# A change to a kernel

A Trainium2 kernel in raw Bass. Each change is traced through the code before it is run; then its result is given, and at the end why.

## The inputs

From the reference program:

~~~python
D_MODEL = 1024
BATCH = 1
SEQ = 256
DEPTH = 2
GRID_W = 64
CTX_LEN = 256
N_MIXERS = 2
GLA_HEADS = 4
GLA_DK = D_MODEL // 2
GLA_DV = D_MODEL
GLA_DK_HEAD = GLA_DK // GLA_HEADS
GLA_DV_HEAD = GLA_DV // GLA_HEADS
GLA_LOW_RANK = 16
GLA_GATE_NORM = 16.0
GLA_CHUNK = 64
ROPE_BASE = 10000.0
NA_HEADS = 16
NA_HEAD_DIM = D_MODEL // NA_HEADS
NA_KH = 8
NA_KW = 16
D_FF = 2816
CONV_W = 3
EPS = 1e-6
DEPTH_2 = 1
N_META = 16
D_MIX = D_MODEL
D_HYENA = D_MIX // 2
D_HGRN = D_MIX - D_HYENA
HYENA_ORDER = 2
SHORT_CONV = 3
FILTER_EMB = 33
FILTER_BANDS = (FILTER_EMB - 1) // 2
FILTER_HIDDEN = 64
DECAY_TARGET = 1e-2
FAST_DECAY_PCT = 0.3
SLOW_DECAY_PCT = 1.5
HGRN_HEAD_DIM = 128
HGRN_HEADS = D_HGRN // HGRN_HEAD_DIM
CHUNK = 64
N_GROUPS = 8
EXPERTS_PER_GROUP = 8
N_EXPERTS = N_GROUPS * EXPERTS_PER_GROUP
TOP_K = 2
D_EXPERT = D_MODEL // 2
MOE_BLOCK = 128
D_HYENA_PROJ = (HYENA_ORDER + 1) * D_HYENA
D_HGRN_PROJ = 5 * D_HGRN
D_IN_PROJ = D_HYENA_PROJ + D_HGRN_PROJ
def setup_inputs(seed=0):
    out = dict(first_inputs(seed))
    for name, value in second_inputs(seed + 1).items():
        if name != "x":
            out[name + "_2"] = value
    return out
def setup_inputs(seed=0):
    import zlib
    import numpy as np
    out = dict(_drawn_inputs(seed))
    spreads = {}
    factors = {'norm1_g': 3.395,
     'norm2_g': 3.411,
     'ffn_conv_b': 3.646,
     'gla_a_b': 3.18,
     'gla_norm_g': 5.121,
     'na_rpb': 7.567,
     'conv_b_2': 2.674,
     'filt_freq_2': 6.135,
     'hyena_norm_2': 5.34,
     'lb_fwd_2': 8.0,
     'lb_bwd_2': 8.0,
     'hgrn_norm_2': 6.954,
     'norm_mix_2': 3.166,
     'norm_ffn_2': 4.088,
     'norm_final_2': 5.642}
    for name, (base, spread) in spreads.items():
        noise = np.random.default_rng([zlib.crc32(name.encode()), seed]).standard_normal(out[name].shape)
        drawn = base * np.exp(spread * noise) if base else spread * noise
        out[name] = __import__('jax').numpy.asarray(drawn.astype(out[name].dtype))
    for name, factor in factors.items():
        out[name] = (out[name] * factor).astype(out[name].dtype)
    return out
~~~

## The kernel

This version passes the check below. Parts that the changes do not touch are left out, as marked.

~~~python
from contextlib import ExitStack
import numpy as np
import concourse.bass as bass
from concourse import mybir
F32 = mybir.dt.float32
F32R = mybir.dt.float32r
I32 = mybir.dt.int32
U32 = mybir.dt.uint32
ALU = mybir.AluOpType
ACT = mybir.ActivationFunctionType
AX_X = mybir.AxisListType.X
P = 128
D = 1024
DC = D // P
# ... lines 15 to 18 left out
HEADS = 4
CH = 64
# ... lines 21 to 26 left out
HY = 512
HC = HY // P
EMB, HID = 33, 64
NE, NG, EPG = 64, 8, 8
DE = 512
# ... lines 32 to 34 left out
GE = P // 32
NGRP = NE // GE
EXTRA = (2 * NT - 1) // WIN
MIDDLE = NGRP // 2
KEY = 512
NSLOT = 8
# ... lines 41 to 50 left out
DFT_N = 512 + TAIL_M
COLS = [("c2", 2 * DC), ("n1", 2 * DC), ("n2", 2 * DC), ("fin", DC), ("ada_b2", 2 * 96),
        ("fcw", 2 * 3 * FC), ("fcb", 2 * FC), ("gab", 2 * HEADS), ("gng", 2),
        ("cw2", 3 * 12), ("cb2", 12), ("skip", 2 * HC), ("hyn", HC), ("lb", 16), ("hgn", HEADS),
# ... lines 55 to 63 left out
KR = {"desc": (0, 8), "eio": (8, NE), "iota": (8 + NE, P)}
KR_N = 8 + NE + P
ADA_N = 6 * D // 512
# ... lines 67 to 69 left out
def first_block_slabs():
    out = []
    def add(kind, layer, index, kc, w, free, slot, after=None):
        out.append((kind, layer, index, kc, w, free, slot, after))
    def wide(kind, slots, frees, order=None):
        for s, f in enumerate(frees):
            add(kind, 0, order[s] if order else s, DC, 512, f, slots[s])
    for g in range(ADA_EARLY):
        add("ada_w", 0, g, DC, 512, ("ada_mm", g + 1), g)
    wide("gla_w_in", [0, 1, 2, 3, 0, 1], [("gla_qk_mm", 4), ("gla_qk_mm", 8), ("gla_v_mm", 8), ("gla_v_mm", 16), ("gla_r_mm", 8), ("gla_r_mm", 16)])
    for g in range(ADA_EARLY, 2 * ADA_N):
        i = g - ADA_EARLY
        add("ada_w", g // ADA_N, g % ADA_N, DC, 512, ("ada_mm", g + 1), i % 3, ("gla_r_mm", 16) if i == 2 else None)
    wide("gla_w_out", [2, 0], [("proj_mm", 4), ("proj_mm", 8)])
    turn = [0]
    def slot():
        turn[0] += 1
        return (1, 3, 2, 0)[(turn[0] - 1) % 4]
    def ffn(l):
        for j in range(FC // 2):
            add("ffn_w_in", l, j, DC, 512, ("ffn_in_mm", 44 * l + 4 * j + 4), slot(), ("gla_y_tr", HEADS) if l == 0 and j == 1 else None)
        for m in range(DC):
            add("ffn_w_out", l, m, FC, P, ("ffn_out_mm", 8 * l + m + 1), slot())
    def cycled(kind, frees, order=None):
        wide(kind, [slot() for _ in frees], frees, order)
    ffn(0)
    cycled("na_w_qkv", [("na_q_mm", 4), ("na_q_mm", 8), ("na_k_mm", 4), ("na_k_mm", 8), ("na_v_mm", 8), ("na_v_mm", 16)])
    cycled("na_w_out", [("proj_mm", 12), ("proj_mm", 16)])
    ffn(1)
    cycled("w_in_2", [("hy_mm", 4), ("hy_mm", 8), ("hy_mm", 12), ("hg_mm", 4), ("hg_mm", 8), ("hg_mm", 12), ("hg_v_mm", 6), ("hg_v_mm", 10)],
           [0, 1, 2, 4, 5, 3, 6, 7])
    cycled("w_out_2", [("proj_mm", 19), ("proj_mm", 20)])
    return out
def build(nc, d, out):
    ctx = ExitStack()
    with ctx:
        def sb(name, shape, dt=F32):
            return ctx.enter_context(nc.sbuf_tensor("s_" + name, shape, dt))
        def sb_both(name, shape):
            with nc.sbuf_tensor("s_" + name, shape, F32) as plain:
                pass
            return plain, sb(name + "_r", shape, F32R)
        class Sems(dict):
            def __missing__(self, name):
                self[name] = ctx.enter_context(nc.semaphore(name))
                return self[name]
# ... lines 116 to 122 stand in the diff
        rstd = sb("rstd", [P, TT])
        cols = sb("cols", [P, NCOL])
        ka = sb("ka", [P, KA_N])
        ones = sb("ones", [P, 4, P])
        one1 = sb("one1", [P, P])
        eps = sb("eps", [P, 1])
        g12 = sb("g12", [P, DC])
        meta = ones[:, 1, :].rearrange("p (c n) -> p c n", n=N_META)
        meta_sq = ones[:, 2, :].rearrange("p (c n) -> p c n", n=N_META)
        mod = sb("mod", [P, 2, 48, 2])
        modA = sb("modA", [P, 2, 2, DC, 2])
        AW = (nc.sbuf_bytes_remaining // 4 if not callable(nc.sbuf_bytes_remaining) else nc.sbuf_bytes_remaining() // 4) - 64
        arena, arena_r = sb_both("arena", [P, AW])
        def carve(start=0, tensor=None, limit=None):
            at = [start]
            flat = arena if tensor is None else tensor
            def take(*shape):
# ... lines 140 to 142 left out
                assert at[0] <= (limit or AW), (at[0], AW)
# ... lines 144 to 159 left out
        g_qk, g_v = t(8, TT), t(4, D)
# ... lines 161 to 168 left out
        assert t.at[0] + DC * 48 <= AW
# ... lines 170 to 172 left out
        g_w_hi = [tr(DC, 256) for _ in range(2)] + [ring_r[2][:, 2048 * k:2048 * k + 2048].rearrange("p (c n) -> p c n", n=256) for k in range(2)]
# ... lines 174 to 176 left out
        g_r = ring[3][:, :].rearrange("p (t n) -> p t n", n=D)
# ... lines 178 to 189 left out
        assert f_at + DC * TT <= w_at and f_at - 4 * TT + (FC - DC) * TT <= w_at - 320
# ... lines 191 to 207 left out
        n_q, n_k, n_v, n_bias, n_s01 = t(DC, NT), t(DC, TT), t(4, D), t(4, TT), t(2, TT)
        assert t.at[0] <= f_at
# ... lines 210 to 212 left out
        assert t.at[0] <= w_at
# ... lines 214 to 216 left out
        hflat = hT[:, :, :].rearrange("p a b -> p (a b)")
        xflat = xT[:, :, :].rearrange("p a b -> p (a b)")
        zT = xflat[:, 0:DC * NT].rearrange("p (a b) -> p a b", b=NT)
        h2T = hflat[:, 0:DC * T2].rearrange("p (a b) -> p a b", b=T2)
        w_dft = xflat[:, DC * T2:DC * T2 + 3 * DFT_N].rearrange("p (a b) -> p a b", b=DFT_N)
        w_inv = hflat[:, DC * T2:DC * T2 + 5 * T2].rearrange("p (a b) -> p a b", b=T2)
# ... lines 223 to 225 left out
        q_q, q_k, q_lf, q_g, q_v = t(HEADS, T2), t(2 * HEADS, T2), t(2 * HEADS, T2), t(2, HY), t(3, HY)
# ... lines 227 to 229 left out
        assert t.at[0] <= q_at + DC * T2
# ... lines 231 to 235 left out
        assert t0.at[0] <= DC * T2
        f_a, f_h, f_z, f_w12, f_k = t(T2), t(T2), t(T2), t(2, HID), t(T2)
        assert t.at[0] <= w_at
# ... lines 239 to 246 left out
        u_tok, yf = t(3, HY), t(6, HY)
        t = carve()
        r_lg, r_t1, r_t2 = t(2, NG + NE), t(2, NE), t(2, NE)
        r_sm, r_oh, r_M = t(20, 2), t(6, 16), t(3, 2, NE)
        r_cnt, r_key, r_gate, r_kg, r_kx = t(7, NE), t(2, 2), t(2, 2), t(2, 2), t(2, 2)
        r_off, r_tab, r_cur, r_T = t(EXTRA), t(EXTRA + 1), t(1), t(4, P)
        assert t.at[0] <= DC * T2
        t = carve(DC * T2)
        z_tok, r_h2 = t(2, D), t(2, D)
        e_xw, y_at = t(2, DC, P), t.at[0]
        y_g = t(2, D)
# ... lines 258 to 261 left out
        slot_at = [t.at[0], t.at[0] + 4096]
        t = carve(t.at[0] + 2 * 4096)
        kr, wr, gains = t(KR_N), t(DC, NG + NE), t(2, D)
        def slot(n):
            return ring[n][:, :]
        slabs = first_block_slabs()
        place, place_r, landed, free, owner, count = [], [], [], [], {}, {}
        slot_of = [x[6] for x in slabs]
        for n, (_, _, _, kc, w, f, s, after) in enumerate(slabs):
            count[s] = count.get(s, 0) + 16
            place.append(slot(s)[:, 0:kc * w].rearrange("p (c n) -> p c n", n=w))
            place_r.append(ring_r[s][:, 0:kc * w].rearrange("p (c n) -> p c n", n=w))
            landed.append((f"slab_in{s}", count[s]))
            free.append(after or owner.get(s))
            owner[s] = f
        FIRST = {}
        n = 0
        for name, k in (("ada", ADA_EARLY), ("gla", 6), ("ada_late", 2 * ADA_N - ADA_EARLY), ("gla_out", 2), ("ffn0", FC // 2), ("ffn0_out", DC),
                        ("na", 6), ("na_out", 2), ("ffn1", FC // 2), ("ffn1_out", DC), ("in2", 8), ("out2", 2)):
            FIRST[name] = n
            n += k
        assert n == len(slabs)
        def in_slab(l, j):
            return FIRST[f"ffn{l}"] + j
        def ada_slab(g):
            return FIRST["ada"] + g if g < ADA_EARLY else FIRST["ada_late"] + g - ADA_EARLY
        spec_slab, out2_slab = FIRST["in2"] + 6, FIRST["out2"]
        spec_ring, out2_ring = [slot_of[spec_slab + i] for i in range(2)], [slot_of[out2_slab + i] for i in range(2)]
# ... lines 290 to 301 stand in the diff
        GLA_AHEAD = 5
        g_scan = kg[:, KG["scan"][0]:KG["scan"][0] + TT]
        G_ORDER = [[4, 5, 6, 7, 0, 1, 2, 3], [7, 6, 5, 4, 3, 2, 1, 0]]
        def g_u(i, c):
            return pb[2 + c % 2][:, 256 * (i % 4 // 2):256 * (i % 4 // 2) + 256]
        def block32(x, late):
            return x.rearrange("p (c n) -> p c n", n=CH)[:, :, CH // 2 * late:CH // 2 * late + CH // 2]
        A_CONV = 2 * FC
        H_TILES = [(N_META, 128), (N_META + 128, 128), (0, N_META)]
        A_CUM, A_DECAY, A_DECAYED, A_ATT, A_KD, A_U, A_STATE, A_O, A_EV, A_GATE = 8, 56, 32, 8, 8, 16, 56, 4, 24, 16
        H_U = [{0: (4, 1), 1: (5, 0), 2: (4, 2)}, {2: (4, 3), 3: (5, 1), 1: (5, 2)}]
        H_FROM = [{0: 0, 1: 1, 2: 2, 3: 3}, {2: 4, 1: 5, 0: 6}]
        HY_BANKS = [((0, 1, 2), ((3, 4), (5, 6), (3, 4)), (0, 1, 2, 7)), ((4, 5, 6), ((0, 1), (2, 3), (0, 1)), (4, 5, 6, 7))]
        def main1(x):
            return x[:, N_META:T2]
        def main(x):
            return x[:, :, N_META:T2]
        norms = {}
# ... lines 320 to 323 left out
            norms[name] = (seen[0], seen[1])
            seen[0] += chunks
            seen[1] += 1
        norm_plan("n1_0", DC)
        for name in ("n2_0", "n1_1", "n2_1", "fin"):
            norm_plan(name, DC)
        norm_plan("hyena", HC)
        def sq_sum(name):
            o = AW - W_HALF if name in ("n2_0", "n2_1") else AW - W_OUT - TT
            return arena[:, o:o + TT]
        @block.sync
        def _(sp):
            sp.dma_start(xT[:, :, :], d["xT"].rearrange("p (c t) -> p c t", t=TT)).then_inc(S["xT_in"], 16)
            for n in range(len(slabs)):
                if free[n]:
                    sp.wait_ge(S[free[n][0]], free[n][1])
                if n == out2_slab:
# ... lines 341 to 356 stand in the diff
            n_extra = sp.value_load(table[0:1, EXTRA:EXTRA + 1], min_val=0, max_val=EXTRA)
            with sp.Fori(0, EXTRA) as j:
                with sp.If(j < n_extra):
                    e = sp.value_load(table[0:1, bass.ds(j, 1)], min_val=0, max_val=NE - 1)
# ... lines 361 to 371 stand in the diff
            sp.wait_ge(S["stored"], 32)
        @block.gpsimd
        def _(pool):
            for i, n in ((0, 1024), (3, 512)):
                pool.memset(ones[:, i, :], 1.0 / n).then_inc(S["ones_set"], 1)
            pool.memset(one1[:, :], 1.0).then_inc(S["ones_set"], 1)
            pool.memset(ada_sc, 0.0).then_inc(S["zeroed"], 1)
            pool.memset(eps[:, :], EPS).then_inc(S["ones_set"], 1)
            for hd in range(8):
                h, p = hd // 2, hd % 2
                for i, (x, y) in enumerate(((g_e3[:, two(h, p), :], g_qk[:, h, :]), (g_tm[:, p, :], g_qk[:, 4 + h, :]))):
                    pool.wait_ge(S["decay"], 7 * hd + 5 + i)
                    pool.tensor_tensor(x, x, y, ALU.mult).then_inc(S["late_decayed"], 1)
            def add_squares(name, T):
                q0, _ = norms[name]
                total = sq_sum(name)[:, 0:T]
                for c in range(1, DC - 1):
# ... lines 389 to 431 left out
            pool.wait_ge(S["o_mm"], A_O + HEADS)
# ... lines 433 to 436 left out
        def _(pe):
# ... lines 438 to 498 left out
            def project(slab, src, T, ahead, per, norm):
                for m in range(DC):
# ... lines 501 to 503 left out
                    for c in range(DC):
                        last = mm(pb[m % 4][:, 0:T], w[:, c, 128 * (m % 4):128 * (m % 4) + 128], src(c),
                                  start=c == 0, stop=c == DC - 1)
                    last.then_inc(S["proj_mm"], 1)
# ... lines 508 to 594 left out
            def scan_scores(hd):
# ... lines 596 to 603 left out
                for c in range(8):
                    src, to = CH * c + CH // 2 * dr, CH * c + CH // 2 * (1 - dr)
                    last = mm(pb[0][src % P:src % P + CH // 2, to:to + CH // 2], g_dk[:, p, src:src + CH // 2], g_dm[:, p, to:to + CH // 2],
# ... lines 607 to 615 left out
            def scan_updates(hd, part):
                h, dr = hd // 2, hd % 2
                if part == 0:
                    pe.wait_ge(S["kd_cp"], hd + 1)
                if hd or part:
                    pe.wait_ge(S["state"], 7 * hd + 4 * part)
                for i in range(4 * part, 4 + 3 * part):
# ... lines 623 to 626 left out
            def scan_out(h):
# ... lines 628 to 631 left out
                for tt in range(4):
# ... lines 633 to 635 left out
                    for i, (c, dr) in enumerate(terms):
# ... lines 637 to 640 left out
            def y_turn(h):
                pe.wait_ge(S["gate_y"], 4 * h + 4)
# ... lines 643 to 666 left out
            for m in range(GLA_AHEAD):
# ... lines 668 to 673 left out
                if m == 2:
                    y_turn(HEADS - 1)
            pe.wait_ge(S["gla_y_ev"], 2 * HEADS)
            for m in range(DC):
# ... lines 678 to 683 left out
                last.then_inc(S["proj_mm"], 1)
# ... lines 685 to 690 left out
            for part, (name, T) in enumerate((("na_q", NT), ("na_k", TT))):
                for u in range(8):
                    k = 4 * part + u // 2
# ... lines 694 to 697 left out
                    elif part:
                        pe.wait_ge(S["na_q_ev"], u + 5)
                    for c in range(DC):
                        if part + u == 0:
# ... lines 702 to 724 left out
            for k in range(8, 12):
                wh, wl = w_half[k % 3], half(place_r[FIRST["na"] + k // 2], k % 2)
                pe.wait_ge(S["w_lo"], W_GLA + W_FFN + k + 1)
                for u in range(4):
                    if k == 8:
                        pe.wait_ge(S["na_k_ev"], u + 5)
                    elif k == 10:
# ... lines 732 to 760 left out
            def in2(slab, units, name, ev, prev, ahead=0):
# ... lines 762 to 773 left out
                for u in range(first, units):
# ... lines 775 to 779 left out
                    elif prev:
# ... lines 781 to 793 left out
            for k in range(12, 16):
                wh, wl = w_half[k % 3], half(place_r[FIRST["in2"] + k // 2], k % 2)
                pe.wait_ge(S["w_lo"], W_IN2 + k + 1)
                for u, (t0, m) in enumerate(H_TILES if k < 14 else H_TILES[:2]):
# ... lines 798 to 802 left out
            def head_scores(h):
# ... lines 804 to 807 left out
                late = CH // 2
                for dr in range(2):
                    for tt in range(2):
                        o, t0 = P * (2 * dr + tt), P * tt
                        x = late * (1 - dr)
                        mm(pb[2][:, o:o + P].rearrange("p (c n) -> p c n", n=CH)[:, :, x:x + late], e2[:, dr, t0:t0 + P],
                           tg[:, dr, t0:t0 + P].rearrange("p (c n) -> p c n", n=CH)[:, :, x:x + late], start=True, stop=True)
                        for c in range(2):
                            r0 = CH * c + late * dr
                            last = mm(pb[2][r0:r0 + late, o + r0:o + r0 + late], e2[:, dr, t0 + r0:t0 + r0 + late], tg[:, dr, t0 + r0:t0 + r0 + late],
# ... lines 818 to 836 left out
            def head_out(h):
# ... lines 838 to 841 left out
                if h >= 2:
                    pe.wait_ge(S["gate_y"], A_GATE + 2 * (h - 1))
                for tt in range(2):
# ... lines 845 to 848 left out
                    for i, (c, dr, st) in enumerate(terms):
# ... lines 850 to 853 left out
            def filter_rows(g):
# ... lines 855 to 857 left out
                for b, src in enumerate((f_h, f_hn)):
                    if g % 3 < 2:
                        last = mm(pb[b][:, :], src[:, t0:t0 + n], fw[:, od, :], start=True, stop=True)
                    else:
                        for r in range(4):
                            last = mm(pb[b][32 * r:32 * r + 32, :], src[:, LATE_T:T2], fw[:, od, :], start=True, stop=True, skip_group_check=True)
# ... lines 864 to 867 left out
            def spectrum(g):
# ... lines 869 to 874 left out
                for a, kt in enumerate(order):
# ... lines 876 to 880 left out
                    else:
                        for ri, src in enumerate((f_hs, f_hd)):
# ... lines 883 to 885 left out
                            last = mm(bank[32 * ri:32 * ri + m, :], w_dft[rows, kt, 512 + 32 * ri:512 + 32 * ri + m], src[rows, od, kt, :],
# ... lines 887 to 921 left out
            for h in range(HEADS):
                pe.wait_ge(S["gate_y"], A_GATE + 2 * HEADS)
# ... lines 924 to 928 left out
            for od in range(2):
                turn_b, dft_b, inv_b = HY_BANKS[od]
                for c in range(HC):
                    if od:
                        pe.wait_ge(S["hy_z"], c + 1)
                    for i in range(2):
                        last = pe.transpose(pb[turn_b[i]][:, 128 * c:128 * c + 128], hy_u[:, c, P * i:P * i + P], ident)
                        if c == HC - 1:
# ... lines 937 to 940 left out
                    if c == HC - 1:
                        last.then_inc(S["u_tr"], 1)
                FOUR = [(0, 0), (0, 1), (1, 0), (1, 1)]
                def late_tokens():
                    if not od:
                        pe.wait_ge(S["kd_cp"], A_KD + HEADS + 2)
                    for r, (i, ri) in enumerate(FOUR):
                        mm(pb[dft_b[i][ri]][:, :], dft_w(2 * ri + i, 2, r0=32 * r), u_tok[32 * r:32 * r + 32, 2, :], start=True, stop=False,
                           skip_group_check=True)
                def transform(i):
                    if i == 2:
                        pe.wait_ge(S["yf"], 3 * od + 1)
# ... lines 953 to 960 left out
                def back(i):
                    pe.wait_ge(S["yf"], 3 * od + i + 1)
                    m, tiles = (TAIL_M, (4,)) if i == 2 else (P, (i, 2 + i))
                    for c in range(HC):
                        if c == HC - 1 and i == 0 and not od:
                            pe.wait_ge(S["kd_cp"], A_KD + 2 * HEADS)
                        for n in tiles:
                            last = mm(pb[inv_b[c]][:, 0:T2], yf[0:m, n, 128 * c:128 * c + 128], w_inv[0:m, n, :], start=n == 0, stop=n == 4)
                        if i == 2:
                            last.then_inc(S["idft_mm"], 1)
# ... lines 971 to 980 left out
            def residual_and_scan(b):
# ... lines 982 to 985 left out
                last.then_inc(S["z_mm"], 1)
# ... lines 987 to 989 left out
            norm_sum("hyena", HC, 3, T2, 512)
# ... lines 991 to 994 left out
            pe.wait_ge(S["hyena_y"], HC)
            for b, (i, hf) in enumerate(TH):
# ... lines 997 to 999 left out
                last.then_inc(S["proj_mm"], 1)
            for b, (i, hf) in enumerate(TH):
                pe.wait_ge(S["h2_set"], i + 6)
                for c in range(4):
                    last = pe.transpose(pb[4 + b][:, P * c:P * c + P], r_h2[:, i, 512 * hf + P * c:512 * hf + P * c + P], ident)
                last.then_inc(S["h2_tr"], 1)
            pe.wait_ge(S["route_in"], 48)
            pe.wait_ge(S["h2T_act"], 2)
            pe.wait_ge(S["h2T_dve"], 2)
            for i in range(2):
                for c in range(DC):
                    last = mm(pb[0][:, 72 * i:72 * i + 72], r_h2T[:, c, P * i:P * i + P], wr[:, c, :], start=c == 0, stop=c == DC - 1)
            last.then_inc(S["h2_tr"], 1)
            pe.wait_ge(S["route_M"], 1)
            mm(pb[1][:, 0:64], striu, r_M[:, 2, 0, :], start=True, stop=True)
            for j in range(2):
                mm(pb[1][:, 64:128], one1[:, :] if j == 0 else striu, r_M[:, 2, j, :], start=j == 0, stop=j == 1)
# ... lines 1017 to 1026 stand in the diff
                        last = mm(pb[6 + hf][:, P * c:P * c + n], r_h2[:, i, 512 * hf + P * c:512 * hf + P * c + P], r_S[:, buf, i, 0:n],
                                  start=i == 0, stop=i == 1, skip_group_check=True)
                return last
            def sgt_turn(buf, n):
                for i in range(2):
                    last = pe.transpose(pb[5][0:n, P * i:P * i + P], r_Sg[:, buf, i, 0:n], ident)
                return last
            def gate_up(b, x, w):
                for c in range(DC):
                    for q in range(4):
                        last = mm(pb[b][32 * q:32 * q + 32, 0:256], x[:, c, :], w[q // 2][:, c, 256 * (q % 2):256 * (q % 2) + 256],
                                  start=c == 0, stop=c == DC - 1, skip_group_check=True)
                return last
            def hid_turn(b):
                for a in range(2):
                    last = pe.transpose(pb[2][:, 64 * a:64 * a + 64], e_hid[0:64, b, P * a:P * a + P], ident[0:64, 0:64])
                return last
            def down(b, w):
                for a in range(2):
                    for half_ in range(2):
                        for q in range(4):
                            last = mm(pb[3 + b][32 * q:32 * q + 32, 0:256], e_hT[:, b, 64 * a + 32 * half_:64 * a + 32 * half_ + 32],
                                      w[:, 2 * half_ + a, 256 * q:256 * q + 256], start=a + half_ == 0, stop=a + half_ == 2, skip_group_check=True)
                return last
# ... lines 1051 to 1060 left out
                if g >= 2:
                    pe.wait_ge(S["z_add"], 4 * (g - 1))
                sgt_turn(g % 2, P).then_inc(S["sgt_mm"], 1)
            def combine(g):
                pe.wait_ge(S["y_act"], 2 * GE * (g + 1))
                pe.wait_ge(S["y_dve"], 2 * GE * (g + 1))
                pe.wait_ge(S["sgt_cp"], min(g + 2, NGRP))
                for k in range(4):
                    if k == 0 and g >= 1:
                        pe.wait_ge(S["z_add"], 4 * g)
                    if k == 3:
                        pe.wait_ge(S["z_add"], 4 * g + 1)
                    combine_mm(g % 2, k, P).then_inc(S["comb_mm"], 1)
            def expert(e):
                g, j, b = e // GE, e % GE, e % 2
                if j == 0:
                    pe.wait_ge(S["xw_cp0"], g + 1)
# ... lines 1078 to 1084 stand in the diff
                if j in (1, 2) and g + 1 < NGRP:
                    gather(g + 1, j - 1)
                if j == 3 and g + 1 < NGRP:
# ... lines 1088 to 1094 stand in the diff
                    pe.wait_ge(S["y_dve"], 2 * (e - 1))
                down(b, w).then_inc(S["down_mm"], 1)
            gather(0, 0)
            gather(0, 1)
            slots_turned(0)
            for e in range(GE * MIDDLE):
                expert(e)
            combine(MIDDLE - 1)
            pe.wait_ge(S["tables"], 1)
            n_extra = pe.value_load(r_tab.bitcast(I32)[0:1, EXTRA:EXTRA + 1], min_val=0, max_val=EXTRA)
            with pe.Fori(0, EXTRA) as j:
                with pe.If(j < n_extra):
                    pe.wait_ge(S["z_add"], 4 * MIDDLE)
                    pe.wait_ge(S["xw_cp1"], MIDDLE + 1)
                    pe.wait_ge(S["sgt_cp"], MIDDLE + 1)
                    pe.wait_ge(S["x_dve"], 7 * j + X_SET)
                    gather_mm(1, 0, WIN)
# ... lines 1112 to 1125 stand in the diff
                            pe.wait_ge(S["x_dve"], 7 * j + X_Z)
                        combine_mm(1, k, WIN).then_inc(S["x_pe"], 1)
                    pe.wait_ge(S["x_done"], j + 2)
            for e in range(GE * MIDDLE, NE):
                expert(e)
            combine(NGRP - 1)
        @block.scalar
        def _(act):
            table = [None]
            TABLE_OF = {ACT.Exp: LOG_EXP, ACT.Ln: LOG_EXP, ACT.Silu: ACT.Silu, ACT.Sigmoid: ACT.Sigmoid, ACT.Sin: ACT.Sin}
            def tables(name):
                if table[0] != name:
                    act.preload_act_table_set(LOG_EXP) if name == LOG_EXP else act.preload_act_table(name)
                    table[0] = name
            def A(out, in_, func, **kw):
                if func in TABLE_OF:
                    tables(TABLE_OF[func])
                return act.activation(out, in_, func, **kw)
# ... lines 1144 to 1162 left out
            def copies(n, mmsem, evsem, bank, dst, func=ACT.Copy, scale=None, ahead=0):
                for u in range(n):
# ... lines 1165 to 1167 left out
                    A(o, b, func, **({} if scale is None else {"scale": scale(u)})).then_inc(S[evsem], 1)
            def copy(mmsem, count, evsem, bank, dst, func=ACT.Copy, **kw):
                act.wait_ge(S[mmsem], count)
# ... lines 1171 to 1180 left out
            def squares(name, chunks, src, made=None):
                q0, _ = norms[name]
                for c in range(chunks):
                    square(q0, c, src(c), made)
# ... lines 1185 to 1215 left out
            def half_hi(k, slab, done, before=None):
# ... lines 1217 to 1220 left out
                elif before:
                    act.wait_ge(S[before[0]], before[1])
# ... lines 1223 to 1263 left out
            act.wait_ge(S["xT_in"], 16)
# ... lines 1265 to 1270 left out
            def gla_w_in_hi(k):
# ... lines 1272 to 1275 left out
                elif k >= 2:
# ... lines 1277 to 1295 left out
            def gate_log(hd):
# ... lines 1297 to 1301 left out
                A(e2, pb[4][:, :], ACT.Abs, bias=col("gab", HEADS * dr + h)).then_inc(S["gl_act"], 1)
# ... lines 1303 to 1366 left out
            y_turned(HEADS - 1)
# ... lines 1368 to 1519 left out
            for h in range(HEADS):
                act.wait_ge(S["kd_tr"], A_KD + HEADS + 2 * (h // 2) + 2)
                o = 256 * (h % 2)
                A(y_cat[:, HC + h, N_META:T2], pb[6 + h // 2][:, o:o + 256], ACT.Copy, scale=col("hgn", h)).then_inc(S["kd_cp"], 1)
# ... lines 1524 to 1531 left out
            squares("hyena", HC, lambda c: hy_u[:, c, :], ("hy_z", HC, 1))
            root_factor("hyena", HC, 3, T2)
# ... lines 1534 to 1543 left out
            A(n_rstd[:, 0, :], n_rstd[:, 0, :], ACT.Ln, bias=eps[:, 0:1], scale=1.0 / D).then_inc(S["n_act"], 1)
# ... lines 1545 to 1557 left out
            def gathered(g):
                act.wait_ge(S["xw_mm"], 2 * g + 1)
                A(e_xw[:, g % 2, 0:4, :], pb[6][:, :].rearrange("p (c n) -> p c n", n=P), ACT.Copy).then_inc(S["xw_cp0"], 1)
# ... lines 1561 to 1565 left out
            def expert(e):
                g, j, b = e // GE, e % GE, e % 2
                act.wait_ge(S["gu_mm"], e + 1)
# ... lines 1569 to 1576 left out
                if e >= 2:
                    act.wait_ge(S["down_mm"], e - 1)
                hidden_turned(b).then_inc(S["hT_cp"], 1)
                act.wait_ge(S["down_mm"], e + 1)
# ... lines 1581 to 1587 left out
            for e in range(GE * MIDDLE):
                expert(e)
            act.wait_ge(S["tables"], 1)
            n_extra = act.value_load(r_tab.bitcast(I32)[0:1, EXTRA:EXTRA + 1], min_val=0, max_val=EXTRA)
            with act.Fori(0, EXTRA) as j:
                with act.If(j < n_extra):
                    act.wait_ge(S["x_pe"], 8 * j + X_GU)
                    silu(1).then_inc(S["x_act"], 1)
                    act.wait_ge(S["x_pe"], 8 * j + X_TURN)
                    hidden_turned(1).then_inc(S["x_act"], 1)
            for e in range(GE * MIDDLE, NE):
                expert(e)
            tables(LOG_EXP)
            for i in range(2):
# ... lines 1602 to 1604 left out
                A(n_rstd[:, 1, i:i + 1], n_acc[:, 1, i:i + 1], ACT.Ln, bias=eps[:, 0:1], scale=1.0 / D).then_inc(S["n_act"], 1)
# ... lines 1606 to 1611 left out
        def _(dve):
# ... lines 1613 to 1639 left out
            def norm_plain(name, T, chunks, dst, src, gain, done):
                rsq(name, T)
                for c in range(chunks):
                    STT(out=dst(c), in0=src(c), scalar=gain(c), in1=rstd[:, 0:T], op0=ALU.mult, op1=ALU.mult).then_inc(S[done], 1)
                dve.wait_ge(S[done], chunks)
                dve.sem_inc(S["norm_done"], 1)
            def residual(m, mmsem, done, bank, T, l, part, ahead=0):
                dve.wait_ge(S[mmsem], ahead + m + 1)
                for hf in range(T // NT):
                    v = xT[:, m, NT * hf:NT * hf + NT]
                    STT(out=v, in0=pb[bank][:, NT * hf:NT * hf + NT], scalar=mod[:, l, 8 * part + m, hf:hf + 1], in1=v,
                        op0=ALU.mult, op1=ALU.add).then_inc(S[done], 1)
            def taps(dst, src, w0, w2, halves, done):
                n = dst.shape[1] // halves
                dv = dst.rearrange("p (a n) -> p a n", n=n)
                sv = src.rearrange("p (a n) -> p a n", n=n)
# ... lines 1656 to 1739 left out
            def gate_min(hd):
# ... lines 1741 to 1745 left out
                TS(tm, pb[4][:, :], col("gab", HEADS * dr + h), 0.0, ALU.add, ALU.min).then_inc(S["gl_min"], 1)
# ... lines 1747 to 1752 left out
            def cumulate(hd):
                dr, p = hd % 2, hd % 2
                src = gate_min(hd)
# ... lines 1756 to 1758 left out
                step(dve.tensor_tensor_scan(tb, g_scan, src, 0.0, ALU.mult, ALU.add))
# ... lines 1760 to 1766 left out
                if dr == 1:
                    step(TTn(v(tm), at(tb, CH - 1), v(tb), ALU.subtract))
                    step(TTn(tb, tm, src, ALU.add))
# ... lines 1770 to 1772 left out
            def decayed(hd):
                h, dr, p = hd // 2, hd % 2, hd % 2
                q, k = g_qk[:, h, :], g_qk[:, 4 + h, :]
                for i, (b, x) in enumerate(((g_e2[:, p, :], k), (g_tg[:, p, :], q), (block32(g_dk[:, p, :], dr), block32(k, dr)),
# ... lines 1777 to 1795 left out
            def late_columns(b):
                k, (l, s) = ADA_BATCH[b], divmod(ADA_AT[b], ADA_N)
# ... lines 1798 to 1800 left out
            def states(hd):
# ... lines 1802 to 1804 left out
                for i, c in enumerate(od[:-1]):
# ... lines 1806 to 1817 left out
            def gated(h):
                dve.wait_ge(S["gla_r_ev"], 8)
                dve.wait_ge(S["o_ev"], 6 * h + 6)
                for tt in range(4):
                    y, o = g_r[:, tt, 256 * h:256 * h + 256], 256 * (tt % 2)
                    STT(out=y, in0=pb[6 + tt // 2][:, o:o + 256], scalar=g_n[:, 4 * (h % 2) + tt:4 * (h % 2) + tt + 1], in1=y, op0=ALU.mult, op1=ALU.mult)\
                        .then_inc(S["gate_y"], 1)
# ... lines 1825 to 1853 left out
            gated(HEADS - 1)
# ... lines 1855 to 1861 left out
            for m in range(DC):
                residual(m, "proj_mm", "proj_x", m % GLA_AHEAD, TT, 0, 2)
# ... lines 1864 to 1896 left out
            for m in range(DC):
                residual(m, "proj_mm", "proj_x", m % 4, NT, 1, 2, DC)
# ... lines 1899 to 1956 left out
            def head_cumulate(h):
                tb, tm, tg, e2, e3, qe3 = q_set[h % 2]
                src = q_lf[:, 2 * h:2 * h + 2, :]
# ... lines 1960 to 1963 left out
                step(dve.tensor_tensor_scan(tb.rearrange("p a b -> p (a b)"), q_scan, src.rearrange("p a b -> p (a b)"), 0.0, ALU.mult, ALU.add))
                b0, b1, m0, m1 = tb[:, 0, N_META:T2], tb[:, 1, N_META:T2], tm[:, 0, N_META:T2], tm[:, 1, N_META:T2]
                step(TTn(halves64(m1), at64(b1, CH - 1), halves64(b1), ALU.subtract))
                step(TTn(b1, m1, src[:, 1, N_META:T2], ALU.add))
# ... lines 1968 to 1972 left out
            def head_decayed(h):
# ... lines 1974 to 1977 left out
                for i, (o, a, b) in enumerate(((e2, e2, main(k)), (tg, tg, q), (qe3, e3, q), (main(tm), main(tm), main(k)),
# ... lines 1979 to 2009 left out
            def head_gated(h):
                dve.wait_ge(S["o_ev"], A_EV + 4 * h + 4)
                for tt in range(2):
                    y = q_g[:, tt, P * h:P * h + P]
                    STT(out=y, in0=pb[6 + h % 2][:, P * tt:P * tt + P], scalar=q_n[:, 2 * h + tt:2 * h + tt + 1], in1=y, op0=ALU.mult, op1=ALU.mult)\
                        .then_inc(S["gate_y"], 1)
# ... lines 2016 to 2056 left out
            for od in range(2):
                for i in range(3):
                    m = TAIL_F if i == 2 else P
                    dve.wait_ge(S["dft_mm"], 3 * od + i + 1)
                    if od + i:
                        dve.wait_ge(S["yf"], 3 * od + i)
                    if od == 0 and i == 0:
                        dve.wait_ge(S["spec_ev"], 10)
                        step(dve.memset(yf[0:TAIL_M, 4, :], 0.0))
                    if od == 1 and i == 0:
                        dve.wait_ge(S["idft_mm"], HC)
                    b = HY_BANKS[od][1][i]
                    if i < 2:
                        ur, ui = [pb[x][:, :] for x in b]
                        hr, hi = spec[od][:, i, :], spec[od][:, 2 + i, :]
                        yr, yi = yf[:, i, :], yf[:, 2 + i, :]
                    else:
                        (ur, ui), (hr, hi), (yr, yi) = [(x[0:m, :], x[32:32 + m, :]) for x in (pb[b[0]], spec[od][:, 4, :], yf[:, 4, :])]
# ... lines 2075 to 2080 left out
                    TTn(yi, t0_, t1_, ALU.add).then_inc(S["yf"], 1)
                for c in range(HC):
                    dve.wait_ge(S["idft_mm"], HC * od + c + 1)
# ... lines 2084 to 2086 left out
                    step(STT(out=v, in0=v, scalar=col("skip", HC * od + c), in1=pb[HY_BANKS[od][2][c]][:, 0:T2], op0=ALU.mult, op1=ALU.add))
                    TTn(v, v, hy_u[:, 4 * (od + 1) + c, :], ALU.mult).then_inc(S["hy_z"], 1)
            dve.wait_ge(S["hy_z"], 2 * HC)
            norm_plain("hyena", T2, HC, lambda c: y_cat[:, c, :], lambda c: hy_u[:, c, :], lambda c: col("hyn", c), "hyena_y")
            for b in range(4):
                i, hf = b // 2, b % 2
                dve.wait_ge(S["proj_mm"], 2 * DC + b + 1)
# ... lines 2094 to 2104 left out
            step(dve.tensor_copy(r_lg, pb[0][:, 0:144].rearrange("p (t e) -> p t e", e=NG + NE)))
# ... lines 2106 to 2150 left out
            eio, iota = kr[:, 8:8 + NE], kr[:, 8 + NE:8 + NE + P]
            step(TTn(r_t2, pb[1][:, 0:128].rearrange("p (t e) -> p t e", e=NE), eio.unsqueeze(1).to_broadcast([P, 2, NE]), ALU.add))
# ... lines 2153 to 2156 left out
            step(dve.tensor_copy(cnt, pb[1][:, 128:128 + NE]))
# ... lines 2158 to 2169 left out
            def chosen(g):
                if g >= 1:
                    dve.wait_ge(S["S_set"], 2 * g)
                step(TS(r_kg, r_key, -float(KEY * GE * g), None, ALU.add))
# ... lines 2174 to 2178 left out
            def gathered(g):
                dve.wait_ge(S["xw_mm"], 2 * g + 2)
                dve.tensor_copy(e_xw[:, g % 2, 4:8, :], pb[7][:, :].rearrange("p (c n) -> p c n", n=P)).then_inc(S["xw_cp1"], 1)
# ... lines 2182 to 2193 left out
            def extra_tables():
# ... lines 2195 to 2198 left out
                step(dve.tensor_tensor_scan(incl, one1[:, 0:NE], ex, 0.0, ALU.mult, ALU.add))
                step(dve.tensor_copy(r_tab.bitcast(I32)[:, EXTRA:EXTRA + 1], incl[:, NE - 1:NE]))
# ... lines 2201 to 2213 left out
            def expert(e):
                g, j, b = e // GE, e % GE, e % 2
# ... lines 2216 to 2219 left out
                if j == 0:
                    if g >= 1 and g != MIDDLE:
# ... lines 2222 to 2226 left out
                dve.wait_ge(S["down_mm"], e + 1)
# ... lines 2228 to 2233 left out
            for e in range(GE * MIDDLE):
# ... lines 2235 to 2241 left out
            added(MIDDLE - 1)
            n_extra = dve.value_load(r_tab.bitcast(I32)[0:1, EXTRA:EXTRA + 1], min_val=0, max_val=EXTRA)
            with dve.Fori(0, EXTRA) as j:
                with dve.If(j < n_extra):
                    dve.wait_ge(S["x_done"], j + 1)
                    dve.wait_ge(S["z_add"], 4 * MIDDLE)
                    dve.tensor_copy(r_cur, r_off[:, bass.ds(j, 1)]).then_inc(S["x_dve"], 1)
# ... lines 2249 to 2259 left out
                    dve.wait_ge(S["x_pe"], 8 * j + X_GATHER)
                    for hf in range(2):
                        dve.tensor_copy(e_xw[:, 1, 4 * hf:4 * hf + 4, 0:WIN], pb[6 + hf][:, :].rearrange("p (c n) -> p c n", n=P)[:, :, 0:WIN])
# ... lines 2263 to 2265 left out
                    dve.wait_ge(S["x_pe"], 8 * j + X_DOWN)
# ... lines 2267 to 2269 left out
                    for k in range(4):
                        dve.wait_ge(S["x_pe"], 8 * j + X_DOWN + k + 1)
# ... lines 2272 to 2277 left out
            for e in range(GE * MIDDLE, NE):
# ... lines 2279 to 2284 left out
def channel_columns(i):
# ... lines 2286 to 2293 left out
    return np.ascontiguousarray(np.concatenate([c(parts[n], HID if n in ("fb1", "fb2", "ffr") else P) for n, _ in COLS]).T)
# ... lines 2295 to 2303 left out
def constants():
# ... lines 2305 to 2308 left out
    k_a = np.concatenate([np.eye(P, dtype=f)] + masks + [(p[:, None] < p[None, :]).astype(f)], 1)
# ... lines 2310 to 2321 left out
    k_g = np.concatenate([perm, np.cos(ang).astype(f), np.sin(ang).astype(f), scan], 1)
# ... lines 2323 to 2326 left out
    scan2 = np.concatenate([scan2, scan2] + causal, 1)
    th = 2 * np.pi * ((np.arange(T2)[:, None] * np.arange(NF)[None, :]) % NFFT) / NFFT
    re, im = np.cos(th), -np.sin(th)
    dft = np.concatenate([re[:, 0:128], im[:, 0:128], re[:, 128:256], im[:, 128:256], re[:, 256:], np.zeros((T2, 32 - TAIL_F)), im[:, 256:]], 1).astype(f)
    late = np.zeros((4, 32, DFT_N), f)
    late[:, 32 - (T2 - 256):] = dft[256:]
    dft = np.concatenate([dft[:256], late.reshape(P, DFT_N)], 0)
# ... lines 2334 to 2336 left out
    idft = np.concatenate([re[:256], im[:256], re[256:], np.zeros((32 - TAIL_F, T2)), im[256:]], 0).astype(f)
# ... lines 2338 to 2340 left out
    z = np.concatenate([t[:, None], np.cos(a2), -np.sin(a2)], 1).astype(f)
# ... lines 2342 to 2345 left out
    k_r = np.concatenate([np.tile(np.arange(8, 0, -1, dtype=f), (P, 1)), np.tile(KEY * np.arange(NE, dtype=f), (P, 1)),
# ... lines 2347 to 2349 left out
_EXPERT = ["w_gate_2", "w_up_2", "w_down_2"]
def by_partition(w):
    e, k, n = w.shape
    return w.reshape(e, k // P, P, n).transpose(0, 2, 1, 3).reshape(e, P, k // P * n)
def slab_array(i):
    out = np.zeros((len(first_block_slabs()), P, 4096), np.float32)
    for n, (kind, layer, index, kc, w, _, _, _) in enumerate(first_block_slabs()):
        m = np.asarray(i[kind][layer], np.float32)
        if kind == "ffn_w_in":
            m = np.concatenate([m[:, 256 * index:256 * index + 256], m[:, D_FF + 256 * index:D_FF + 256 * index + 256]], 1)
        else:
            m = m[:, w * index:w * index + w]
        out[n, :, 0:kc * w] = m.reshape(kc, P, w).transpose(1, 0, 2).reshape(P, kc * w)
    return out
def kernel(**inputs):
    import concourse.bacc as bacc
    from concourse.bass_utils import run_bass_kernel_spmd as run
    i = {k: np.asarray(v) for k, v in inputs.items()}
    a = dict(constants())
    a["xT"] = by_partition(np.concatenate([i["x"][0], i["ctx"][0]]).T[None])[0]
    a["slabs"] = slab_array(i)
    w1 = np.asarray(i["gla_a_w1"][0], np.float32)
    a["gla_aw1"] = by_partition(np.concatenate([w1[0], np.zeros_like(w1[0]), w1[1]], 1)[None])[0]
    a["metaT"] = i["meta_tokens_2"].T
    a["cols"] = channel_columns(i)
    a["k_gains"] = np.tile(np.stack([i["norm_ffn_2"][0], i["norm_final_2"]])[None], (P, 1, 1))
    a["na_bias"] = bias_windows(i["na_rpb"][0])
# ... lines 2377 to 2384 stand in the diff
    out = nc.dram_tensor("out_y", (NT, D), F32, kind="ExternalOutput").ap()
    build(nc, handles, out)
    r = run(nc, [arrays], core_ids=[0])
    return np.asarray(r.results[0]["out_y"])[None]
~~~

## The check

Each version is built for the chip and then run in the instruction-level simulator with its race detector on. The run must end, and the outputs must be finite and agree with the reference within bounds. A version can fail by a data race, a semaphore race, a deadlock, NaN or inf, wrong values, a read of memory that it has not written, or a refusal by the build. The simulator fills memory that was never written with NaN and refuses most reads of bytes that still belong to an earlier tile.

## Change 1, to the kernel above

~~~diff
--- before.py
+++ after.py
@@ -116,7 +116,10 @@
         S = Sems()
         pb = [ctx.enter_context(nc.psum_tensor(f"bank{i}", [P, 512], F32)) for i in range(8)]
         NRING = 4
-        ring, ring_r = zip(*[sb_both(f"ring{k}", [P, 4096]) for k in range(NRING)])
+        ring_pair, ring_pair_r = zip(*[sb_both(f"ring{i}", [P, 2 * 4096]) for i in range(NRING // 2)])
+        at_ring = {x[6]: (i // 2, 4096 * (i % 2)) for i, x in enumerate(first_block_slabs()[-NRING:])}
+        assert sorted(at_ring) == list(range(NRING))
+        ring, ring_r = [[a[at_ring[n][0]][:, at_ring[n][1]:at_ring[n][1] + 4096] for n in range(NRING)] for a in (ring_pair, ring_pair_r)]
         xT, xT_r = sb_both("xT", [P, DC, TT])
         hT, hT_r = sb_both("hT", [P, DC, TT])
         sq = sb("sq", [P, 2, TT])
@@ -290,12 +293,11 @@
         spec = [ring[r][:, 0:6 * HY].rearrange("p (a b) -> p a b", b=HY) for r in spec_ring]
         hy_tmp = ring[spec_ring[0]][:, 6 * HY:8 * HY].rearrange("p (a b) -> p a b", b=HY)
         f_hs, f_hd = [ring[r][:, 0:6 * HY].rearrange("p (o a b) -> p o a b", o=2, b=HY) for r in out2_ring]
-        e_slot = [arena[:, slot_at[0]:slot_at[0] + 4096], arena[:, slot_at[1]:slot_at[1] + 4096], ring[spec_ring[0]][:, :], hflat,
-                  ring[spec_ring[1]][:, :], xflat, ring[out2_ring[0]][:, :], ring[out2_ring[1]][:, :]]
-        first_free = [("gate_y", 6 * HEADS), ("gate_y", 6 * HEADS), ("yf", 6), ("idft_mm", 2 * HC), ("idft_mm", 2 * HC), ("z_mm", 4),
-                      ("proj_mm", 19), ("proj_mm", 20)]
-        e_ring = {2: spec_ring[0], 4: spec_ring[1], 6: out2_ring[0], 7: out2_ring[1]}
-        e_in = [(f"slab_in{e_ring[i]}", count[e_ring[i]]) if i in e_ring else (f"expert_in{i}", 0) for i in range(NSLOT)]
+        assert slot_at[1] == slot_at[0] + 4096
+        e_both = [arena[:, slot_at[0]:slot_at[0] + 8192], ring_pair[0][:, :], None, ring_pair[1][:, :]]
+        e_pair = [(xflat, hflat) if a is None else (a[:, 0:4096], a[:, 4096:8192]) for a in e_both]
+        LOADS = 3 * NE // 2
+        first_free = [("gate_y", 6 * HEADS), ("idft_mm", 2 * HC), ("z_mm", 4), ("proj_mm", 20)]
         sems = S
         block = ctx.enter_context(nc.Block())
         G_SCALE = 1.0 / GATE_NORM
@@ -341,16 +343,21 @@
                     sp.wait_ge(S["spec_mm"], 10)
                 kc, w = slabs[n][3:5]
                 sp.dma_start(place[n], d["slabs"][n, :, 0:kc * w].rearrange("p (c n) -> p c n", n=w)).then_inc(S[landed[n][0]], 16)
-            weights = (d["w_gate_2"], d["w_up_2"], d["w_down_2"])
             def load(n):
-                if n < NSLOT:
+                p, part = divmod(n, 3)
+                if n < 4:
                     sp.wait_ge(S[first_free[n][0]], first_free[n][1])
-                elif (n - NSLOT) % 3 < 2:
-                    sp.wait_ge(S["gu_mm"], (n - NSLOT) // 3 + 1)
                 else:
-                    sp.wait_ge(S["down_mm"], (n - NSLOT) // 3 + 1)
-                sp.dma_start(e_slot[n % NSLOT], weights[n % 3][n // 3, :, :]).then_inc(S[e_in[n % NSLOT][0]], 16)
-            for n in range(3 * GE * MIDDLE):
+                    q, r = divmod(n - 4, 3)
+                    sp.wait_ge(S["gu_mm" if r < 2 else "down_mm"], 2 * q + r + 1 if r < 2 else 2 * q + 2)
+                src = d["w_gu"][2 * p + part, :, :] if part < 2 else d["w_dd"][p, :, :]
+                if e_both[n % 4] is not None and n < LOADS - 1:
+                    sp.dma_start(e_both[n % 4], src).then_inc(S[f"expert_in{n % 4}"], 16)
+                else:
+                    for a in range(2):
+                        last_half = n == LOADS - 1 and a == 1
+                        sp.dma_start(e_pair[n % 4][a], src[:, 4096 * a:4096 * a + 4096]).then_inc(S["xT_in" if last_half else f"expert_in{n % 4}"], 16)
+            for n in range(LOADS // 2):
                 load(n)
             sp.wait_ge(S["tables"], 1)
             table = r_tab.bitcast(I32)
@@ -361,11 +368,11 @@
                     sp.wait_ge(S["gu_mm"], GE * MIDDLE)
                     sp.wait_ge(S["down_mm"], GE * MIDDLE)
                     sp.wait_ge(S["x_done"], j + 1)
-                    for part in range(3):
-                        v = weights[part][bass.ds(e, 1), :, :].rearrange("o p n -> p (o n)")
-                        sp.dma_start(e_slot[part], v).then_inc(S["x_in"], 16)
+                    sp.dma_start(e_both[0], d["w_gu"][bass.ds(e, 1), :, :].rearrange("o p n -> p (o n)")).then_inc(S["x_in"], 16)
+                    v = d["w_dd"].rearrange("g p (h n) -> g h p n", h=2)[bass.ds((e >> 1).with_bounds(min_val=0, max_val=NE // 2 - 1), 1), bass.ds(e & 1, 1), :, :].rearrange("a b p n -> p (a b n)")
+                    sp.dma_start(e_pair[1][0], v).then_inc(S["x_in"], 16)
             sp.wait_ge(S["x_done"], n_extra + 1)
-            for n in range(3 * GE * MIDDLE, 3 * NE):
+            for n in range(LOADS // 2, LOADS):
                 load(n)
             sp.wait_ge(S["out_set"], 1)
             sp.dma_start(out[0:P, :], r_h2[:, 0, :]).then_inc(S["stored"], 16)
@@ -1017,10 +1024,13 @@
             for j in range(2):
                 last = mm(pb[1][:, 128:192], one1[:, :], r_M[:, 2, j, :], start=j == 0, stop=j == 1)
             last.then_inc(S["h2_tr"], 1)
-            def arrived(n):
-                name, before = e_in[n % NSLOT]
-                pe.wait_ge(S[name], before + 16 * (n // NSLOT + 1))
-                return e_slot[n % NSLOT]
+            def arrived(n, late=0):
+                pe.wait_ge(S[f"expert_in{n % 4}"], (32 if e_both[n % 4] is None else 16) * (n // 4 + 1))
+                if late:
+                    pe.wait_ge(S["xT_in"], 32)
+                return e_pair[n % 4]
+            def gate_up_of(pair):
+                return [w.rearrange("p (c n) -> p c n", n=DE) for w in pair]
             def gather_mm(buf, hf, n):
                 for c in range(4):
                     for i in range(2):
@@ -1078,7 +1088,7 @@
                     pe.wait_ge(S["xw_cp1"], g + 1)
                 if e >= 2:
                     pe.wait_ge(S["hid"], e - 1)
-                gate_up(b, e_xw[:, g % 2, :, 32 * j:32 * j + 32], [arrived(3 * e + part).rearrange("p (c n) -> p c n", n=DE) for part in range(2)])\
+                gate_up(b, e_xw[:, g % 2, :, 32 * j:32 * j + 32], gate_up_of(arrived(3 * (e // 2) + e % 2)))\
                     .then_inc(S["gu_mm"], 1)
                 if j == 0 and g >= 1 and g != MIDDLE:
                     combine(g - 1)
@@ -1088,7 +1098,7 @@
                     slots_turned(g + 1)
                 pe.wait_ge(S["hid"], e + 1)
                 hid_turn(b).then_inc(S["hid_tr"], 1)
-                w = arrived(3 * e + 2).rearrange("p (c n) -> p c n", n=D)
+                w = arrived(3 * (e // 2) + 2, int(e == NE - 1))[e % 2].rearrange("p (c n) -> p c n", n=D)
                 pe.wait_ge(S["hT_cp"], e + 1)
                 if e >= 2:
                     pe.wait_ge(S["y_act"], 2 * (e - 1))
@@ -1112,14 +1122,14 @@
                     gather_mm(1, 1, WIN)
                     sgt_turn(1, WIN).then_inc(S["x_pe"], 1)
                     pe.wait_ge(S["x_dve"], 7 * j + X_XW)
-                    pe.wait_ge(S["x_in"], 48 * j + 48)
-                    gate_up(1, e_xw[:, 1, :, 0:32], [e_slot[part].rearrange("p (c n) -> p c n", n=DE) for part in range(2)]).then_inc(S["x_pe"], 1)
+                    pe.wait_ge(S["x_in"], 32 * j + 32)
+                    gate_up(1, e_xw[:, 1, :, 0:32], gate_up_of(e_pair[0])).then_inc(S["x_pe"], 1)
                     pe.wait_ge(S["x_dve"], 7 * j + X_HID)
                     for a in range(2):
                         last = mm(pb[2][:, 64 * a:64 * a + 64], e_hid[0:64, 1, P * a:P * a + P], ident[0:64, 0:64], start=True, stop=True)
                     last.then_inc(S["x_pe"], 1)
                     pe.wait_ge(S["x_act"], 2 * j + 2)
-                    down(1, e_slot[2].rearrange("p (c n) -> p c n", n=D)).then_inc(S["x_pe"], 1)
+                    down(1, e_pair[1][0].rearrange("p (c n) -> p c n", n=D)).then_inc(S["x_pe"], 1)
                     pe.wait_ge(S["x_dve"], 7 * j + X_Y)
                     for k in range(4):
                         if k == 3:
@@ -2377,8 +2387,9 @@
     a["w_route"] = np.concatenate([i["w_router_group_2"][0], i["w_router_expert_2"][0].reshape(D, NE)], 1)
     for n in _FIRST:
         a[n] = i[n][0]
-    for n in _EXPERT:
-        a[n] = by_partition(i[n][0])
+    gate, up, down = (by_partition(i[n][0]) for n in _EXPERT)
+    a["w_gu"] = np.concatenate([gate, up], 2)
+    a["w_dd"] = np.concatenate([down[0::2], down[1::2]], 2)
     nc = bacc.Bacc("TRN2", target_bir_lowering=False, num_devices=1)
     arrays = {f"in_{n}": np.ascontiguousarray(v) for n, v in a.items()}
     handles = {n: nc.dram_tensor(f"in_{n}", arrays[f"in_{n}"].shape, F32, kind="ExternalInput").ap() for n in a}
~~~

### Trace

Step 1. Hunks in order.
- SBUF: `ring`/`ring_r` become [P, 4096] views of two [P, 8192] tensors, placed by `at_ring`.
- Expert slots: eight single slots become four doubles (`e_both`, `e_pair`). `first_free` shrinks to four entries and `LOADS = 96`. The semaphores are `expert_in0..3`, and `slab_in*` is no longer reused.
- SP `load(n)`: new waits, new sources `w_gu` and `w_dd`, split loads, and a last half that signals `xT_in`.
- SP extras: two DMAs onto `x_in`, the second with a computed index.
- SP tail range: `LOADS // 2 .. LOADS`.
- PE: `arrived`, the gate/up and down operands, and the extras' operands and `x_in` count.
- Host: `w_gu` and `w_dd` replace three arrays.

Step 2. Does `at_ring` pair the right rings? With FC = 22, the `slot()` calls number 19 + 6 + 2 + 19 + 8 + 2 = 56. The last four have turn indices 52..55, so they take slots 1, 3, 2, 0. Thus slot 1 is (0,0), slot 3 is (0,4096), slot 2 is (1,0) and slot 0 is (1,4096), and the assert on the sorted keys holds. `spec_ring` is [1, 3], exactly `ring_pair[0]`. `out2_ring` is [2, 0], exactly `ring_pair[1]`. The bytes total 2 x 32 KiB against 4 x 16 KiB, so `AW` does not move. Printed users such as `ring_r[2][:, 2048 * k:...]` and `ring[n][:, :]` only slice, which a view also allows. Users in left-out lines are not visible.

Step 3. Are the first loads held long enough?
- n=0 covers both arena slots on `gate_y` 24, the value both had before. The new assert requires them to be adjacent.
- n=1 covers both spec rings on `idft_mm` 8. Ring spec_ring[0] formerly needed `yf` 6, as `hy_tmp` lives there. `back(2)` at od=1 waits `yf` >= 3*1+2+1 = 6 before it raises `idft_mm` past 4, so 8 implies `yf` 6.
- n=2 covers xflat and hflat on `z_mm` 4. hflat formerly needed `idft_mm` 8, and SP has already waited for that at n=1.
- n=3 covers the out2 rings on `proj_mm` 20, which includes 19.
Each old condition is kept or strengthened.

Step 4. Which data lands where? `p, part = divmod(n, 3)`. n=0 is expert 0 gate|up, n=1 is expert 1, n=2 is `w_dd[0]`, n=3 is expert 2, n=4 is expert 3 (slot 0) and n=5 is `w_dd[1]`. PE asks for `3 * (e // 2) + e % 2`: e=0 gives 0, e=1 gives 1, e=2 gives 3, e=3 gives 4, e=63 gives 94. Down asks for `3 * (e // 2) + 2`, half `e % 2`: e=3 gives load 5 half 1. The host builds `down[0::2] | down[1::2]`, so half 1 of row 1 is expert 3. Shapes: gate is 8*512 = 4096 columns, viewed with n=DE as 8 chunks; down is 4*1024 = 4096, viewed with n=D as 4 chunks. xflat and hflat hold 8*512 = 4096 each, so xflat takes gate and hflat takes up, the order `w[q // 2]` wants.

Step 5. Is a slot overwritten while it is read? Load n displaces n-4.
- n=4: divmod(0,3) gives `gu_mm` 1, expert 0's gate/up finished.
- n=5: (0,1) gives `gu_mm` 2.
- n=6: (0,2) gives `down_mm` 2, after both halves are read.
- n=47: divmod(43,3)=(14,1) gives `gu_mm` 30, and load 43 was expert 29.
- n=95: divmod(91,3)=(30,1) gives `gu_mm` 62, and load 91 was expert 61.
Each is exact.

Step 6. Can those waits form a cycle? Load 6 feeds expert 4 and needs the downs of 0 and 1. Load 5 feeds the down of expert 2 and needs only gate/up of 1. In general a load with r=2 feeds gate/up of expert 2q+4 and needs down through 2q+1, which PE issues earlier. The r<2 loads reach back further than what they feed. The first half is 48 loads, 16 pairs, 32 experts, equal to `GE * MIDDLE` = 4*8, so SP does not stop short before the extras.

Step 7. Do the semaphore counts agree? Slots 0, 1 and 3 get 16 per load. PE waits `16 * (n // 4 + 1)`: n=0 gives 16, n=44 gives 192, n=94 (slot 2) uses the 32 rule, 32*24 = 768. Slot 2 gets two DMAs of 16 each time, so 32 multiples mean both landed. The Trainium skill's DMA page warns that two DMAs in flight on one semaphore can fill each other's count. Here the awaited total includes both, and the next load of the slot is issued only after PE has passed the wait and consumed the data.

Step 8. The last load, n=95, slot 3: half 0 raises `expert_in3` to 24*16 = 384, and half 1 raises `xT_in` from 16 to 32. Expert 62 waits 384 and reads half 0 only. Expert 63 waits 384 and `xT_in` 32, then reads half 1. Could the second `xT_in` rise meet an early `wait_ge(S["xT_in"], 16)`? The initial xT transfer must have supplied all 16 before ACT passes that wait, and DMA 95 issues behind `gu_mm` 62, far down a chain through ACT and DVE work. The 32 threshold needs both complete increments.

Step 9. Extras. SP waits `gu_mm` 32, `down_mm` 32 and `x_done` j+1, then writes arena slot 0 (8192 wide) and `e_pair[1][0]`. Loads 44 and 45 were the last residents, both consumed by expert 31's down. PE waits `32 * j + 32`: j=0 gives 32, j=1 gives 64, matching two DMAs each. PE reads `e_pair[0]` and `e_pair[1][0]`, the same bytes. Afterwards `x_done` n_extra+1 guards load 48 (`down_mm` 30) and load 49.

Step 10. Is the dynamic source legal? `w_dd` (32, 128, 8192) becomes (32, 2, 128, 4096). Indices e>>1 in 0..31 and e&1 pick one [128, 4096] block, and the final grouping merges two size-1 dims with a contiguous n. Whether the value type offers `>>`, `&` and a known bound for `e & 1` is not settled by the printed lines; `with_bounds` on the shift only suggests familiarity with the builder. The memory arithmetic itself is right. Rows are 32 KiB or 16 KiB contiguous, and with 128 partitions nothing approaches the descriptor limit.

Step 11. Leftover names: no printed line still uses `e_slot`, `e_in`, `weights` or `d["w_gate_2"]`. Left-out lines could, but the printed consumers were all converted.

Step 12. No fault was found. The riskiest new access is the write of load 2 into hflat together with xflat, closed by SP's earlier `idft_mm` 8 wait and `z_mm` 4. Next is the split last load, closed by `pe.wait_ge(S["xT_in"], 32)`. The residual risk is the builder's handling of the `e >> 1` and `e & 1` index. The forecast is a pass.

Verdict before the run: it passes the check (chance of passing: 85 in 100).

### Result

The version passed the check. It also gave the right result on a Trainium2 chip.

## Why change 1 passed

A near version failed with a semaphore race:

~~~text
SemaphoreRace: PE (I-13400) waits for semaphore $124 expert_in3 >= 384, which can be met by SP (I-503) (incremented it to 384) and also by SP (I-504) (incremented it to 400): on hardware the wait may pass after either.
~~~

From that version to this one:

~~~diff
--- before.py
+++ after.py
@@ -356,5 +356,6 @@
                 else:
                     for a in range(2):
-                        sp.dma_start(e_pair[n % 4][a], src[:, 4096 * a:4096 * a + 4096]).then_inc(S[f"expert_in{n % 4}"], 16)
+                        last_half = n == LOADS - 1 and a == 1
+                        sp.dma_start(e_pair[n % 4][a], src[:, 4096 * a:4096 * a + 4096]).then_inc(S["xT_in" if last_half else f"expert_in{n % 4}"], 16)
             for n in range(LOADS // 2):
                 load(n)
@@ -1025,5 +1026,7 @@
             last.then_inc(S["h2_tr"], 1)
             def arrived(n, late=0):
-                pe.wait_ge(S[f"expert_in{n % 4}"], (32 if e_both[n % 4] is None else 16) * (n // 4 + 1) + 16 * late)
+                pe.wait_ge(S[f"expert_in{n % 4}"], (32 if e_both[n % 4] is None else 16) * (n // 4 + 1))
+                if late:
+                    pe.wait_ge(S["xT_in"], 32)
                 return e_pair[n % 4]
             def gate_up_of(pair):
~~~

The risk is the last load, n = 95. `e_both[3]` is not None, but `n < LOADS - 1` is false, so it goes out as two DMAs into slot 3 with no wait between them.

Loads 3 to 91 of that slot raise `expert_in3` 23 times, to 368. The first half raises it to 384, the value expert 62's down waits for before it reads half 0 only.

In the near version the second half raised the same semaphore to 400. The message names exactly this: PE's wait for 384 can be met by SP I-503 or I-504. By the skill's DMA page, each engine of a DMA posts its +1 on its own, so increments from the second half could fill the count while half 0 is partly stale. That harm on the chip is not run.

Here `S["xT_in" if last_half else f"expert_in{n % 4}"]` leaves one DMA that can reach 384, and expert 63 alone adds `pe.wait_ge(S["xT_in"], 32)`. The printed `xT_in` wait for 16 was met by the input load long before.

Slot 2 is also split, but its wait is for both increments, 32 * (n // 4 + 1), and its next load waits for the readers. The deciding rule, one semaphore per DMA when a wait covers only one of them and the other is ordered neither after that wait nor after the DMA it covers, comes from the message and that page.

The trace in hindsight. Step 8 decided it: 384 for half 0, `xT_in` 32 for half 1. Step 7 rightly separated slot 2, where the awaited total covers both DMAs. Step 12 ranked this place second, behind the hflat write. In step 9, "both consumed by expert 31's down" is false if it names the consumer: load 44 is `w_dd[14]`, read by the downs of experts 28 and 29, and load 45 is expert 30's gate and up. As a time bound it holds. The result settles step 10's doubt: the builder accepts `e >> 1` and `e & 1`. Steps 2 and 11 left users in left-out lines open, as did step 8 for any unprinted `xT_in` wait; the pass shows no fault from them.

To carry over. When one load is split into two DMAs so that a reader can start on the first half, check that no increment of the second half goes to the semaphore whose count releases that reader, unless it is ordered after that reader's wait or after the first half's increments. A shared semaphore is sound where the wait covers both DMAs and the next ones are held until it has passed.
